# A change to a kernel

A Trainium2 kernel in Tile. Each change is traced through the code before it is run; then its result is given, and at the end why.

## The inputs

From the reference program:

~~~python
D_MODEL = 1024
BATCH = 1
SEQ = 512
DEPTH = 2
N_MIXERS = 2
D_FF = 2816
CONV_WIDTH = 3
MLSTM_HEADS = 4
MLSTM_QK_DIM = D_MODEL // 2 // MLSTM_HEADS
MLSTM_V_DIM = D_MODEL // MLSTM_HEADS
MLSTM_CHUNK = 64
MLSTM_IN_DIM = 2 * MLSTM_HEADS * MLSTM_QK_DIM + 2 * MLSTM_HEADS * MLSTM_V_DIM + 2 * MLSTM_HEADS
NORM_EPS = 1e-6
kernel_name = "hybrid_shortconv_mlstm_macaron"
_drawn_inputs = setup_inputs
def setup_inputs(seed: int = 0) -> dict:
    key = jax.random.key(seed)
    ks = jax.random.split(key, 20)
    D, F = D_MODEL, D_FF
    n_conv = (DEPTH + 1) // 2
    n_ml = DEPTH // 2
    nrm = lambda k, shape, scale: jax.random.normal(k, shape, jnp.float32) * scale
    forget_bias = jnp.linspace(3.0, 6.0, MLSTM_HEADS, dtype=jnp.float32)
    b_gates = jnp.concatenate([
        nrm(ks[10], (n_ml, MLSTM_HEADS), 0.1),
        forget_bias[None, :] + nrm(ks[11], (n_ml, MLSTM_HEADS), 0.1)], axis=-1)
    return {
        "x": nrm(ks[0], (BATCH, SEQ, D), 1.0),
        "norm_g": 1.0 + nrm(ks[1], (DEPTH, 3, D), 0.02),
        "ffn_w_gate": nrm(ks[2], (DEPTH, 2, D, F), D ** -0.5),
        "ffn_w_up": nrm(ks[3], (DEPTH, 2, D, F), D ** -0.5),
        "ffn_w_down": nrm(ks[4], (DEPTH, 2, F, D), F ** -0.5),
        "conv_w_in": nrm(ks[5], (n_conv, D, 3 * D), D ** -0.5),
        "conv_w": nrm(ks[6], (n_conv, CONV_WIDTH, D), CONV_WIDTH ** -0.5),
        "conv_w_out": nrm(ks[7], (n_conv, D, D), D ** -0.5),
        "mlstm_w_in": nrm(ks[8], (n_ml, D, MLSTM_IN_DIM), D ** -0.5),
        "mlstm_b_gates": b_gates,
        "mlstm_head_norm": 1.0 + nrm(ks[12], (n_ml, MLSTM_HEADS, MLSTM_V_DIM), 0.02),
        "mlstm_w_out": nrm(ks[9], (n_ml, D, D), D ** -0.5),
        "final_norm_g": 1.0 + nrm(ks[13], (D,), 0.02),
    }
def setup_inputs(seed=0):
    import zlib
    import numpy as np
    out = dict(_drawn_inputs(seed))
    spreads = {}
    factors = {}
    for name, (base, spread) in spreads.items():
        noise = np.random.default_rng([zlib.crc32(name.encode()), seed]).standard_normal(out[name].shape)
        drawn = base * np.exp(spread * noise) if base else spread * noise
        out[name] = __import__('jax').numpy.asarray(drawn.astype(out[name].dtype))
    for name, factor in factors.items():
        out[name] = (out[name] * factor).astype(out[name].dtype)
    return out
~~~

## The kernel

This version passes the check below. Parts that the changes do not touch are left out, as marked.

~~~python
from contextlib import ExitStack
import concourse.bass as bass
import concourse.tile as tile
from concourse import mybir
from concourse._compat import with_exitstack
F32 = mybir.dt.float32
F32R = mybir.dt.float32r
I32 = mybir.dt.int32
AF = mybir.ActivationFunctionType
ALU = mybir.AluOpType
P = 128
S = 512
NT = S // P
D = 1024
KD = D // P
FF = 2816
NF = FF // P
NH = 4
DQK = 128
DV = 256
EPS = 1e-6
CB = 8
VW = DV + 2
VP = (NH * DV + 8) // 3
C_G = 0
C_CW = 48
C_HN = 72
C_BG = 80
# ... lines 29 to 37 stand in the diff
    PSUM = bass.MemoryType.PSUM
# ... lines 39 to 46 stand in the diff
    mmp = ctx.enter_context(tc.tile_pool(name="mmp", bufs=6, space=PSUM))
    smp = ctx.enter_context(tc.tile_pool(name="smp", bufs=2, space=PSUM))
    prm = const.tile([P, C_END], F32, name="prm")
    ident = const.tile([P, P], F32, name="ident")
    tri = const.tile([P, P], F32, name="tri")
    ones = const.tile([P, P], F32, name="ones")
    avg = const.tile([P, 1], F32, name="avg")
    avgr = const.tile([P, P], F32R, name="avgr")
    def gcol(idx, d):
        return prm[:, C_G + idx * KD + d : C_G + idx * KD + d + 1]
# ... lines 57 to 103 stand in the diff
            fetch()
        return loaded[pos["chunk"]]
    def next_block():
        if pos["left"] == 0:
            pos["cur"] = next_chunk()
            pos["left"] = CB
        b = CB - pos["left"]
        pos["left"] -= 1
        wh, wl = pos["cur"]
        return wh[:, b * P : (b + 1) * P], wl[:, b * P : (b + 1) * P]
    def mm3(ps, lh, ll, rh, rl, first, last):
        nc.tensor.matmul(ps, lhsT=lh, rhs=rh, start=first, stop=False)
        nc.tensor.matmul(ps, lhsT=lh, rhs=rl, start=False, stop=False)
        nc.tensor.matmul(ps, lhsT=ll, rhs=rh, start=False, stop=last)
    def group(ps, hs, ls, n):
        for k in range(n):
            wh, wl = next_block()
            mm3(ps, wh, wl, hs[k], ls[k], k == 0, k == n - 1)
    def blk(name, p=P, n=S):
        return blkp.tile([P, 516], F32, tag="blk", name=name)[:p, :n]
    def split(src, name, n=S, p=P):
        h = blkp.tile([P, 516], F32R, tag="blk", name=f"{name}h")[:p, :n]
        l = blkp.tile([P, 516], F32R, tag="blk", name=f"{name}l")[:p, :n]
        nc.scalar.copy(h, src)
        nc.vector.tensor_tensor(l, src, f32(h), op=ALU.subtract)
        return h, l
    def rsqrt(y, t, xm, x, n=None):
# ... lines 131 to 133 left out
        nc.vector.tensor_scalar(
            y.bitcast(I32), t.bitcast(I32), -1.0, float(0x5F3759DF), op0=ALU.mult, op1=ALU.add
        )
        nc.vector.tensor_scalar_mul(xm, x, -0.5)
        for _ in range(3):
            nc.vector.tensor_tensor(t, y, y, op=ALU.mult)
            nc.vector.tensor_tensor(t, t, xm, op=ALU.mult)
            nc.vector.scalar_tensor_tensor(y, t, 1.5, y, op0=ALU.add, op1=ALU.mult)
    def rsqrt_small(x, n, name):
        y, t, xm = (
            sml.tile([P, n], F32, tag=f"rs_{k}", name=f"{name}_{k}") for k in "ytm"
        )
        rsqrt(y, t, xm, x)
        return y
    class Norm:
# ... lines 149 to 168 stand in the diff
            if d == 0:
                self.ss = sml.tile([P, S], F32, tag="ss", bufs=1, name=f"ss{self.idx}")
                if self.idx == 0:
                    nc.gpsimd.tensor_tensor(self.ss, h, h, op=ALU.mult)
                else:
                    nc.scalar.activation(self.ss, h, AF.Square)
            else:
                sq = tmp.tile([P, S], F32, tag="sq", name=f"sq{self.idx}_{d}")
                nc.scalar.activation(sq, h, AF.Square)
                eng = nc.gpsimd if self.idx == 0 else nc.vector
                eng.tensor_tensor(self.ss, self.ss, sq, op=ALU.add)
        def stats(self):
            n = self.idx
            sh = tmp.tile([P, S], F32R, tag="t1", name=f"sh{n}")
            sl = tmp.tile([P, S], F32R, tag="t2", name=f"sl{n}")
            nc.scalar.copy(sh, self.ss)
            nc.vector.tensor_tensor(sl, self.ss, f32(sh), op=ALU.subtract)
            ps = smp.tile([P, 512], F32, tag="sm", name=f"st{n}")
# ... lines 187 to 194 stand in the diff
            ps = smp.tile([P, 512], F32, tag="sm", name="rcp")
            for t in range(NT):
                nc.tensor.matmul(
                    ps[:, t : t + 1], lhsT=self.rb[0:1, t * P : (t + 1) * P],
                    rhs=ones[0:1, 0:1], start=True, stop=True,
                )
            self.rcol = sml.tile([P, NT], F32, tag="rcol", bufs=1, name="rcol")
# ... lines 202 to 250 stand in the diff
        nc.sync.dma_start(gb, a["g_last"].rearrange("p (h c) -> p h c", h=2))
# ... lines 252 to 257 stand in the diff
                for j in range(0, P, 32):
                    nc.vector.transpose(
                        zt[j : j + 32, :, d * P + i : d * P + i + 32], r[i : i + 32, :, j : j + 32]
                    )
        def product(y, t, k, w):
            wh, wl = w
            kk = (k % 2) * W
# ... lines 265 to 271 stand in the diff
            zo = zg[:, t, :] if hf else o
            sq = tmp.tile([P, S], F32, tag="sq", name=f"fsq{hf}_{t}")
            n = W // 2 if hf else W
# ... lines 275 to 281 stand in the diff
            nc.vector.tensor_tensor(zo, o, gb[:, hf, :], op=ALU.mult)
            z[hf][t] = zo
            if hf == 0:
                nc.vector.tensor_scalar(
                    ss[:, t, 0:1], ss[:, t, 0:1], -0.5 / D, -0.5 * EPS, op0=ALU.mult, op1=ALU.add
                )
                if t == NT - 1:
                    nc.scalar.activation(warm, ss[:, t, 0:1], AF.Sqrt, scale=-2.0)
        def store(t):
            xm, y0, t1 = (
                sml.tile([P, 1], F32, tag=f"rl_{k}", name=f"rl{k}{t}") for k in "xyt"
            )
            for c in (1, 2):
                nc.vector.scalar_tensor_tensor(
                    xm, ss[:, t, c : c + 1], -0.5 / D, ss[:, t, 0:1] if c == 1 else xm,
                    op0=ALU.mult, op1=ALU.add,
                )
            nc.scalar.activation(y0, xm, AF.Sqrt, scale=-2.0)
            nc.vector.reciprocal(y0, y0)
            nc.vector.scalar_tensor_tensor(t1, y0, xm, y0, op0=ALU.mult, op1=ALU.mult)
            nc.vector.scalar_tensor_tensor(y0, t1, 1.5, y0, op0=ALU.add, op1=ALU.mult)
            nc.scalar.activation(z[0][t], z[0][t], AF.Copy, scale=y0)
            nc.vector.tensor_scalar_mul(z[1][t], z[1][t], y0)
            for hf in (1, 0):
                (nc.scalar if hf == 0 else nc.sync).dma_start(
                    out[t * P : (t + 1) * P, hf * W : (hf + 1) * W], z[hf][t]
                )
# ... lines 309 to 321 stand in the diff
        late = [next_chunk() for _ in range(LATE)]
        for t in range(NT):
            for k in range(NF - 2 * LATE, NF):
                product(Y[t], t, k, late[k // 2 - NF // 2])
            gather(1, t, Y[t])
            store(t)
    def conv_mixer(norm, nxt):
        ph, pl = [None] * KD, [None] * KD
        def epilogue(i, C, H, B):
            w = lambda k: prm[:, C_CW + k * KD + i : C_CW + k * KD + i + 1]
            c1 = tmp.tile([P, S], F32, tag="t1", name=f"cc_{i}")
            h1 = tmp.tile([P, S], F32, tag="t2", name=f"ch_{i}")
            u = blkp.tile([P, 516], F32, tag="blk", name=f"cu_{i}")
            nc.vector.memset(u[:, 0:2], 0.0)
            nc.vector.tensor_tensor(c1, C, norm.rb, op=ALU.mult)
            nc.vector.tensor_tensor(h1, H, norm.rb, op=ALU.mult)
            nc.vector.tensor_tensor(u[:, 2 : 2 + S], c1, h1, op=ALU.mult)
            nc.vector.tensor_scalar_mul(c1, u[:, 0:S], w(0))
            for k in (1, 2):
                nc.vector.scalar_tensor_tensor(
                    c1, u[:, k : k + S], w(k), c1, op0=ALU.mult, op1=ALU.add
                )
            nc.vector.tensor_tensor(h1, B, norm.rb, op=ALU.mult)
            nc.vector.tensor_tensor(h1, h1, c1, op=ALU.mult)
            ph[i], pl[i] = split(h1, f"cp_{i}")
        for i in range(KD):
            C = psum(f"C_{i}")
            group(C, norm.xh, norm.xl, KD)
            H = psum(f"H_{i}")
            group(H, norm.xh, norm.xl, KD)
            if i == 0:
                norm.stats()
            B = psum(f"B_{i}")
            group(B, norm.xh, norm.xl, KD)
            epilogue(i, C, H, B)
        for d in range(KD):
            Y = psum(f"CY_{d}")
            group(Y, ph, pl, KD)
            nc.vector.tensor_tensor(res[d], Y, res[d], op=ALU.add)
            nxt(d)
    def mlstm_mixer(norm, nxt):
        xh, xl = norm.xh, norm.xl
        sig = [None] * 8
        ph, pl = [None] * 8, [None] * 8
        vh = [blkp.tile([P, 2, VW], F32R, tag="blk", name=f"vh{n}") for n in range(2 * NT)]
        vl = [blkp.tile([P, 2, VW], F32R, tag="blk", name=f"vl{n}") for n in range(2 * NT)]
# ... lines 368 to 371 left out
        def values(piece):
            V = [psum(f"V{piece}_{t}") for t in range(NT)]
            for c in range(4):
                wh, wl = next_chunk()
                if piece == 0 and c == 2:
                    norm.stats()
                for t in range(NT):
                    ts = slice(t * P, (t + 1) * P)
# ... lines 380 to 387 left out
        def values_out(piece, V):
            for t in range(NT):
                r = norm.rcol[:, t : t + 1]
                lo = piece * VP - 8
                for hd in range(NH):
# ... lines 393 to 396 left out
                    n, cs = (hd // 2) * NT + t, slice(b - hd * DV, e - hd * DV)
# ... lines 398 to 402 left out
        def osig(*ii):
            fins = []
            for i in ii:
                O = psum(f"O_{i}")
# ... lines 407 to 411 left out
                o1 = tmp.tile([P, S], F32, tag="t1", name=f"o1_{i}")
# ... lines 413 to 418 left out
        norm.columns()
        z = sml.tile([P, NT, 8], F32, tag="z", bufs=1, name="z")
        for t in range(NT):
            nc.vector.scalar_tensor_tensor(
                z[:, t, :], V0[t][:, 0:8], norm.rcol[:, t : t + 1], prm[:, C_BG : C_BG + 8],
                op0=ALU.mult, op1=ALU.add,
# ... lines 425 to 427 left out
        zi, zf = z[:, :, 0:NH], z[:, :, NH : 2 * NH]
        def sm16(name):
            return sml.tile([P, NT, NH], F32, tag=name, bufs=1, name=name)
        e, q, lf, s2 = sm16("lg_e"), sm16("lg_q"), sm16("lg_f"), sm16("lg_s")
        nc.vector.scalar_tensor_tensor(e, zf, -1.0, zf, op0=ALU.mult, op1=ALU.max)
        nc.scalar.activation(e, e, AF.Exp, scale=-1.0)
        nc.vector.tensor_scalar_add(q, e, 2.0)
        nc.vector.reciprocal(q, q)
        nc.vector.tensor_tensor(e, e, q, op=ALU.mult)
        nc.vector.tensor_tensor(s2, e, e, op=ALU.mult)
        nc.vector.tensor_scalar(q, s2, 2.0 / 17.0, 2.0 / 15.0, op0=ALU.mult, op1=ALU.add)
        for c in (13, 11, 9, 7, 5, 3):
            nc.vector.tensor_tensor(q, q, s2, op=ALU.mult)
            nc.vector.tensor_scalar_add(q, q, 2.0 / c)
        nc.vector.tensor_tensor(q, q, s2, op=ALU.mult)
        nc.vector.scalar_tensor_tensor(q, q, 2.0, e, op0=ALU.add, op1=ALU.mult)
        nc.vector.scalar_tensor_tensor(lf, zf, 0.0, q, op0=ALU.min, op1=ALU.subtract)
        Mx = cols = sel = ar = mr = None
        def gate_rows():
            nonlocal Mx, sel, ar, mr
            rows = {}
            for nm, src in (("ig", zi), ("lfr", lf)):
                rp = smp.tile([P, 512], F32, tag="sm", name=f"rp_{nm}")
                for t in range(NT):
                    nc.tensor.matmul(
                        rp[0:NH, t * P : (t + 1) * P], lhsT=src[:, t, :], rhs=ident,
                        start=True, stop=True,
                    )
# ... lines 456 to 462 stand in the diff
            for h in range(NH):
                nc.gpsimd.affine_select(
                    out=sel[:, h, :], in_=ones[0:NH, :], compare_op=ALU.is_equal, fill=0.0,
                    base=-h, pattern=[[0, P]], channel_multiplier=1,
                )
            nc.vector.tensor_tensor_scan(Fc, row1, lfr, 0.0, op0=ALU.mult, op1=ALU.add)
            nc.vector.tensor_tensor(ar, ig, Fc, op=ALU.subtract)
            nc.vector.tensor_tensor_scan(Mx, ar, ar, 0.0, op0=ALU.max, op1=ALU.max)
            nc.vector.tensor_tensor_scan(mr, lfr, ig, 0.0, op0=ALU.add, op1=ALU.max)
            nc.scalar.activation(mr, mr, AF.Exp, scale=-1.0)
            Mx = split(Mx, "Mx", p=NH)
        def gate_columns():
            nonlocal cols
            cp = smp.tile([P, 512], F32, tag="sm", name="cp")
            for n, src in enumerate((ar, mr)):
                for t in range(NT):
                    c0 = n * 16 + t * NH
                    nc.tensor.matmul(
                        cp[:, c0 : c0 + NH], lhsT=src[:, t * P : (t + 1) * P],
                        rhs=ident[0:NH, 0:NH], start=True, stop=True,
                    )
            cols = sml.tile([P, 2, NT, NH], F32, tag="cols", bufs=1, name="cols")
            nc.vector.tensor_copy(
                cols, cp[:, :32].rearrange("p (n t h) -> p n t h", n=2, h=NH)
            )
        def qk(hd, between=None):
            o = []
            for nm, sc in (("q", 1.0), ("k", DQK ** -0.5)):
                Q = psum(f"{nm}{hd}")
                group(Q, xh, xl, KD)
                if nm == "q" and between:
                    between()
                q1 = tmp.tile([P, S], F32, tag="t2", name=f"{nm}s{hd}")
                nc.vector.scalar_tensor_tensor(
                    q1, Q, sc, norm.rb, op0=ALU.mult, op1=ALU.mult
                )
                o.append(split(q1, f"{nm}{hd}"))
            return o
        def scores(hd, qs):
            (qh, ql), (kh, kl) = qs
# ... lines 503 to 509 stand in the diff
                for x in "hl"
            ]
            where = [(0, 0), (1, 0), (2, 0), (1, 384)]
            PT = []
            for j in range(NT):
                n = S - j * P
                js = slice(j * P, (j + 1) * P)
                ps = psum(f"S{hd}_{j}")[:, :n]
                mm3(ps, kh[:, js], kl[:, js], qh[:, j * P :], ql[:, j * P :], True, True)
                w = tmp.tile([P, S], F32, tag="t1", name=f"w{hd}_{j}")[:, :n]
                nc.vector.tensor_scalar(
                    w, mbs[:, j * P :], cols[:, 0, j, hd : hd + 1], 0.0,
                    op0=ALU.subtract, op1=ALU.max,
                )
                nc.scalar.activation(w, w, AF.Exp, scale=-1.0)
                nc.vector.tensor_tensor(w[:, :P], w[:, :P], tri, op=ALU.mult)
                nc.vector.tensor_tensor(w, ps, w, op=ALU.mult)
                b, c0 = where[j]
                h, l = big[0][b][:, c0 : c0 + n], big[1][b][:, c0 : c0 + n]
                nc.scalar.copy(h, w)
                nc.vector.tensor_tensor(l, w, f32(h), op=ALU.subtract)
                PT.append((h, l))
            return PT
        def attend(hd, PT):
            hf, hh = hd // 2, hd % 2
            ss = sml.tile([P, NT], F32, tag="hss", name=f"hss{hd}")
            hq = []
            for i in range(NT):
                ps = psum(f"N{hd}_{i}")
                for j in range(i + 1):
                    cs = slice((i - j) * P, (i - j + 1) * P)
                    mm3(
                        ps[:, :VW], PT[j][0][:, cs], PT[j][1][:, cs],
                        vh[hf * NT + j][:, hh, :], vl[hf * NT + j][:, hh, :], j == 0, j == i,
                    )
                dn = sml.tile([P, 1], F32, tag="dn", name=f"dn{hd}_{i}")
                den = ps[:, DV : DV + 1]
# ... lines 547 to 555 left out
                sq = tmp.tile([P, S], F32, tag="sq", name=f"hsq{hd}_{i}")
# ... lines 557 to 566 left out
        def turn(hd, hq):
            for c in range(2):
                vc = hd * 2 + c
                tp = smp.tile([P, 512], F32, tag="sm", name=f"T{hd}_{c}")
                for i in range(NT):
                    nc.tensor.transpose(
                        out=tp[:, i * P : (i + 1) * P],
                        in_=hq[i][:, c * P : (c + 1) * P],
                        identity=ident,
                    )
                o = tmp.tile([P, S], F32, tag="t2", name=f"ho{hd}_{c}")
                nc.vector.scalar_tensor_tensor(
                    o, tp, prm[:, C_HN + vc : C_HN + vc + 1], sig[vc],
                    op0=ALU.mult, op1=ALU.mult,
                )
                ph[vc], pl[vc] = split(o, f"mp{vc}")
# ... lines 583 to 606 left out
        def out_part(Y, blocks, ks):
            for k in ks:
                wh, wl = blocks[k]
# ... lines 610 to 617 left out
        for d in range(KD):
            if d == 0:
                Y = Y0
                out_part(Y, b0, range(6, 8))
            elif d == 1:
                Y = Y1
                out_part(Y, b1, range(6, 8))
            else:
                Y = psum(f"MY_{d}")
                group(Y, ph, pl, KD)
            nc.vector.tensor_tensor(res[d], Y, res[d], op=ALU.add)
            nxt(d)
    res = []
    for d in range(KD):
        r = resp.tile([P, S], F32, tag="res", name=f"res{d}")
        res.append(r)
    nc.vector.memset(ones, 1.0)
    nc.vector.memset(avg, 1.0 / D)
    nc.vector.memset(f32(avgr), 1.0 / D)
# ... lines 637 to 646 left out
    warm = sml.tile([P, 1], F32, tag="warm", bufs=1, name="warm")
    nc.scalar.activation(warm, ones[:, 0:1], AF.Silu)
    wps = smp.tile([P, 512], F32, tag="sm", name="wps")
    for _ in range(WARM):
        nc.tensor.matmul(wps[:, :P], lhsT=avgr, rhs=avgr, start=True, stop=True)
    for step in START:
        if isinstance(step, int):
            nc.sync.dma_start(res[step], a["xT"][step])
        else:
# ... lines 656 to 671 stand in the diff
    mlstm_w_in, mlstm_b_gates, mlstm_head_norm, mlstm_w_out, final_norm_g,
):
    import numpy as np
    import concourse.bacc as bacc
    from concourse.bass_utils import run_bass_kernel_spmd
    def c(t):
# ... lines 678 to 688 stand in the diff
    mw = np.asarray(mlstm_w_in)[0]
    mv = np.concatenate([mw[:, 3072:3080], mw[:, 1024:2048]], axis=1)
    mv = mv.reshape(4, 2, P, 3, VP).transpose(3, 0, 2, 1, 4)
    prm = np.concatenate(
        [
            np.asarray(norm_g).reshape(6 * KD, P).T,
            np.asarray(conv_w)[0].reshape(3 * KD, P).T,
            np.asarray(mlstm_head_norm)[0].reshape(8, P).T,
            np.broadcast_to(np.asarray(mlstm_b_gates)[0][None, :], (P, 8)),
# ... lines 698 to 711 stand in the diff
        "m_qk": cols(mw[:, 0:1024], 8),
        "m_v": c(mv).reshape(3, 4, P, 2 * VP),
        "m_o": cols(mw[:, 2048:3072], 8),
        "m_out": cols(np.asarray(mlstm_w_out)[0], KD),
    }
    nc = bacc.Bacc("TRN2", target_bir_lowering=False, num_devices=1)
    arrays, aps = {}, {}
    for name, arr in ins.items():
        arrays[f"in_{name}"] = arr
        aps[name] = nc.dram_tensor(
            f"in_{name}", arr.shape, mybir.dt.from_np(arr.dtype), kind="ExternalInput"
        ).ap()
    out = nc.dram_tensor("out_y", (S, D), F32, kind="ExternalOutput").ap()
    with tile.TileContext(nc) as tc:
        trunk_kernel(tc, aps, out)
    r = run_bass_kernel_spmd(nc, [arrays], core_ids=[0])
    return np.ascontiguousarray(np.asarray(r.results[0]["out_y"]).reshape(1, S, D))
~~~

## The check

Each version is built for the chip and then run in the instruction-level simulator with its race detector on. The run must end, and the outputs must be finite and agree with the reference within bounds. A version can fail by a data race, a semaphore race, a deadlock, NaN or inf, wrong values, a read of memory that it has not written, or a refusal by the build. The simulator fills memory that was never written with NaN and refuses most reads of bytes that still belong to an earlier tile. Tile gives a tile its slot at its first write; tiles of one tag take their slots in the order in which the code first writes them, while other ready work may be reordered; a deadlock over slots is found when the kernel is built.

## Change 1, to the kernel above

~~~diff
--- before.py
+++ after.py
@@ -29,9 +29,13 @@
 C_END = 88
 WARM = 18
 START = [
-    0, (0, 0), (1, 0), 1, (2, 0), (3, 0), 2, 3,
-    (0, 1), (1, 1), 4, (2, 1), (3, 1), 5, 6, 7,
+    0, (0, 0), (1, 0), 1, (0, 1), (1, 1), 2, 3,
+    (2, 0), (3, 0), 4, 5, (2, 1), (3, 1), 6, 7,
 ]
+NU = NF // 2
+GROUPS = ((0, 6), (6, NU))
+HT = S // 2
+KH = KD // 2
 @with_exitstack
 def trunk_kernel(ctx: ExitStack, tc: tile.TileContext, a: dict, out: bass.AP):
     nc = tc.nc
@@ -39,8 +43,8 @@
     const = ctx.enter_context(tc.tile_pool(name="const", bufs=1))
     resp = ctx.enter_context(tc.tile_pool(name="resp", bufs=KD))
     xp = ctx.enter_context(tc.tile_pool(name="xp", bufs=1))
-    blkp = ctx.enter_context(tc.tile_pool(name="blkp", bufs=45))
-    rawp = ctx.enter_context(tc.tile_pool(name="rawp", bufs=4))
+    blkp = ctx.enter_context(tc.tile_pool(name="blkp", bufs=41))
+    rawp = ctx.enter_context(tc.tile_pool(name="rawp", bufs=1))
     wp = ctx.enter_context(tc.tile_pool(name="wp", bufs=4))
     tmp = ctx.enter_context(tc.tile_pool(name="tmp", bufs=2))
     sml = ctx.enter_context(tc.tile_pool(name="sml", bufs=2))
@@ -57,47 +61,97 @@
     def f32(t):
         return t.bitcast(F32)
     stream = []
+    def plain(ap):
+        stream.append((None, [ap]))
+    def fast_unit(l, j, u, last):
+        b11, b12, b21, b22 = (a["w_gu"][l, j, u, n] for n in range(4))
+        x, y = ("x", l, j, u), ("y", l, j, u)
+        first_of_group = u in [g[0] for g in GROUPS] or (l, j, u) == (0, 0, 1)
+        stream.append((x, [b22, b12]))
+        stream.append((y, [b11]))
+        if first_of_group:
+            plain(b21)
+        else:
+            plain(a["w_gu"][l, j, u - 1, 3])
+        stream.append((x, [b11]))
+        if not first_of_group:
+            plain(b21)
+        stream.append((y, [b12]))
+        stream.append((x, [b21]))
+        if last:
+            plain(b22)
     for l in range(2):
         for j in range(2):
-            for f in range(NF):
-                stream.append(a["w_gate"][l, j, f])
-                stream.append(a["w_up"][l, j, f])
-            for c in range(NF):
-                stream.append(a["w_last"][c] if (l, j) == (1, 1) else a["w_down"][l, j, c])
+            for g, (u0, u1) in enumerate(GROUPS):
+                for u in range(u0, u1):
+                    if (l, j, u) == (0, 0, 0):
+                        for n in range(4):
+                            plain(a["w_gu"][l, j, u, n])
+                    else:
+                        fast_unit(l, j, u, u == u1 - 1)
+                if (l, j, g) == (1, 1, 1):
+                    for c in range(2 * (u1 - u0)):
+                        plain(a["w_last"][c])
+                else:
+                    for c in range(2 * u0, 2 * u1):
+                        plain(a["w_down"][l, j, c])
             if j == 0 and l == 0:
                 for i in range(KD):
                     for part in (1, 2, 0):
-                        stream.append((a["c_in"][i, part]))
+                        plain((a["c_in"][i, part]))
                 for d in range(KD):
-                    stream.append((a["c_out"][d]))
+                    plain((a["c_out"][d]))
             if j == 0 and l == 1:
                 O = lambda *ii: [a["m_o"][i] for i in ii]
                 QK = lambda h: [a["m_qk"][h], a["m_qk"][4 + h]]
                 V = lambda p: [a["m_v"][p, c] for c in range(4)]
-                stream += V(0) + O(0, 1) + QK(0) + QK(1) + QK(2) + V(1)
-                stream += O(2, 3) + V(2) + QK(3) + O(4, 5) + O(6, 7)
+                for ap in (
+                    V(0) + O(0, 1) + QK(0) + QK(1) + QK(2) + V(1)
+                    + O(2, 3) + V(2) + QK(3) + O(4, 5) + O(6, 7)
+                ):
+                    plain(ap)
                 for d in range(KD):
-                    stream.append(a["m_out"][d])
+                    plain(a["m_out"][d])
     loaded = []
-    pos = {"chunk": -1, "left": 0}
+    pos = {"chunk": -1, "left": 0, "plain": 0}
     LOOK = 3
+    RAW = {"rx": 2, "ry": 1, "rz": 2}
+    chains = {}
+    def raw_tile(tag, n):
+        return rawp.tile([P, CB * P], F32, tag=tag, bufs=RAW[tag], name=f"{tag}{n}")
     def fetch():
         n = len(loaded)
-        w = stream[n].shape[-1]
-        raw = rawp.tile([P, CB * P], F32, tag="raw", name=f"raw{n}")[:, :w]
+        key, aps = stream[n]
+        w = aps[0].shape[-1]
+        if key is None:
+            near = any(k is not None for k, _ in stream[max(0, n - 5) : n + 6])
+            if near:
+                tag = "rz"
+            else:
+                tag = ("rz", "rx", "rz", "rx", "ry")[pos["plain"] % 5]
+                pos["plain"] += 1
+            raw = raw_tile(tag, n)[:, :w]
+            nc.sync.dma_start(raw, aps[0])
+        else:
+            if key not in chains:
+                chains[key] = raw_tile("r" + key[0], n)
+                nc.sync.dma_start(chains[key], aps[0])
+                aps = aps[1:]
+            raw = chains[key]
+            for ap in aps:
+                nc.gpsimd.dma_start(raw, ap, accum_op=ALU.add)
         wh = wp.tile([P, CB * P], F32R, tag="wh", name=f"wh{n}")[:, :w]
         wl = wp.tile([P, CB * P], F32R, tag="wl", name=f"wl{n}")[:, :w]
-        nc.sync.dma_start(raw, stream[n])
         nc.scalar.copy(wh, raw)
         nc.vector.tensor_tensor(wl, raw, f32(wh), op=ALU.subtract)
         loaded.append((wh, wl))
     first = {}
     def fetch_half(n, hf):
         if hf == 0:
-            first[n] = rawp.tile([P, CB * P], F32, tag="raw", name=f"raw{n}")
+            first[n] = raw_tile(("rx", "rx", "rz", "rz")[n], n)
         hs = slice(hf * S, hf * S + S)
         first[n, hf] = first[n][:, hs]
-        nc.sync.dma_start(first[n, hf], stream[n][:, hs])
+        nc.sync.dma_start(first[n, hf], stream[n][1][0][:, hs])
     def next_chunk():
         pos["chunk"] += 1
         while len(loaded) < min(len(stream), pos["chunk"] + 1 + LOOK):
@@ -149,20 +203,85 @@
         def __init__(self, idx):
             self.idx = idx
             self.xh, self.xl = [None] * KD, [None] * KD
+            self.xg = [None] * KD
             self.ss = None
+            self.sp = {}
+        def operands(self):
+            self.xhl = [xp.tile([P, KD, S], F32R, tag=f"x{x}", name=f"x{x}{self.idx}") for x in "hl"]
         def scaled(self, d):
             h = res[d]
             g = gcol(self.idx, d)
             if d == 0:
-                self.xhl = [xp.tile([P, KD, S], F32R, tag=f"x{x}", name=f"x{x}{self.idx}") for x in "hl"]
+                self.operands()
             xh, xl = (x[:, d, :] for x in self.xhl)
             nc.scalar.activation(xh, h, AF.Copy, scale=g)
             nc.vector.scalar_tensor_tensor(
                 xl, h, g, f32(xh), op0=ALU.mult, op1=ALU.subtract
             )
             self.xh[d], self.xl[d] = xh, xl
+        def gained(self, d):
+            self.xg[d] = blk(f"xg{self.idx}_{d}")
+            nc.scalar.activation(
+                self.xg[d], res[d], AF.Copy, scale=gcol(self.idx, d)
+            )
+        def kept(self, d, n=S):
+            if d == 0:
+                self.operands()
+            xh, xl = (x[:, d, :n] for x in self.xhl)
+            nc.scalar.copy(xh, self.xg[d][:, :n])
+            nc.vector.tensor_tensor(xl, self.xg[d][:, :n], f32(xh), op=ALU.subtract)
+            self.xh[d], self.xl[d] = xh, xl
+        def pair(self, kb, which):
+            if (kb, which) not in self.sp:
+                self.sp[kb, which] = [
+                    blkp.tile([P, 516], F32R, tag="blk", name=f"s{which}{x}{self.idx}_{kb}")[:, :S]
+                    .rearrange("p (a t) -> p a t", a=2)
+                    for x in "hl"
+                ]
+            return self.sp[kb, which]
+        def between_tokens(self, kb):
+            x = self.xg[kb]
+            s = tmp.tile([P, S], F32, tag="sq", name=f"s3_{self.idx}_{kb}")[:, :HT]
+            nc.vector.tensor_tensor(s, x[:, :HT], x[:, HT:], op=ALU.subtract)
+            h, l = (t[:, 1, :] for t in self.pair(kb, 1))
+            nc.scalar.copy(h, s)
+            nc.vector.tensor_tensor(l, s, f32(h), op=ALU.subtract)
+        def between_features(self, kb):
+            x, y = self.xg[kb], self.xg[kb + KH]
+            s = tmp.tile([P, S], F32, tag="t1", name=f"s5_{self.idx}_{kb}")
+            s = s.rearrange("p (a t) -> p a t", a=2)
+            q = tmp.tile([P, S], F32, tag="t2", name=f"s4_{self.idx}_{kb}")[:, :HT]
+            nc.vector.tensor_tensor(s[:, 0, :], y[:, HT:], x[:, HT:], op=ALU.subtract)
+            nc.vector.scalar_tensor_tensor(
+                s[:, 1, :], s[:, 0, :], -1.0, x[:, :HT], op0=ALU.mult, op1=ALU.subtract
+            )
+            nc.vector.scalar_tensor_tensor(
+                q, s[:, 1, :], -1.0, y[:, :HT], op0=ALU.mult, op1=ALU.subtract
+            )
+            h, l = self.pair(kb, 0)
+            nc.scalar.copy(h, s)
+            nc.vector.tensor_tensor(l, s, f32(h), op=ALU.subtract)
+            h, l = (t[:, 0, :] for t in self.pair(kb, 1))
+            nc.scalar.copy(h, q)
+            nc.vector.tensor_tensor(l, q, f32(h), op=ALU.subtract)
+        def operand(self, name, kb):
+            if name in ("11", "12", "22"):
+                d = kb + (name[1] == "2") * KH
+                ts = slice(HT, S) if name[0] == "2" else slice(0, HT)
+                return [x[:, d, ts] for x in self.xhl]
+            which, n = {"s5": (0, 0), "s2": (0, 1), "s4": (1, 0), "s3": (1, 1)}[name]
+            return [t[:, n, :] for t in self.pair(kb, which)]
         def feed(self, d):
             self.scaled(d)
+            self.square(d)
+        def feed_fast(self, d):
+            self.gained(d)
+            if d < KH:
+                self.kept(d, HT)
+                self.between_tokens(d)
+            else:
+                self.kept(d)
+                self.between_features(d - KH)
             self.square(d)
         def square(self, d):
             h = res[d]
@@ -187,8 +306,7 @@
             nc.tensor.matmul(ps, lhsT=avgr, rhs=sh, start=True, stop=False)
             nc.tensor.matmul(ps, lhsT=avgr, rhs=sl, start=False, stop=True)
             self.rb = sml.tile([P, S], F32, tag="rb", bufs=1, name=f"rb{n}")
-            t = tmp.tile([P, S], F32, tag="sq", name=f"rt{n}")
-            xm = tmp.tile([P, S], F32, tag="sq", name=f"rx{n}")
+            t, xm = blk(f"rt{n}"), blk(f"rx{n}")
             nc.vector.tensor_scalar_add(self.ss, ps, EPS)
             rsqrt(self.rb, t, xm, self.ss)
         def columns(self):
@@ -202,49 +320,116 @@
             nc.vector.tensor_copy(self.rcol, ps[:, :NT])
     def psum(name):
         return mmp.tile([P, 512], F32, tag="mm", name=name)
+    def fast_product(ps, norm, name, first=False, last=False):
+        wh, wl = next_chunk()
+        for kb in range(KH):
+            xh, xl = norm.operand(name, kb)
+            for f in range(2):
+                o = ps[:, f * HT : (f + 1) * HT]
+                c = slice((kb * 2 + f) * P, (kb * 2 + f + 1) * P)
+                st = first and kb == 0 and f == 0
+                en = last and kb == KH - 1
+                nc.tensor.matmul(o, lhsT=wh[:, c], rhs=xh, start=st, stop=False, skip_group_check=True)
+                nc.tensor.matmul(o, lhsT=wh[:, c], rhs=xl, start=False, stop=False, skip_group_check=True)
+                nc.tensor.matmul(o, lhsT=wl[:, c], rhs=xh, start=False, stop=en, skip_group_check=True)
     def ffn(tag, norm, nxt):
         ph, pl = [None] * NF, [None] * NF
-        def epilogue(f, G, U):
-            gs = tmp.tile([P, S], F32, tag="t1", name=f"gs{tag}_{f}")
-            us = tmp.tile([P, S], F32, tag="t2", name=f"us{tag}_{f}")
-            nc.vector.tensor_tensor(gs, G, norm.rb, op=ALU.mult)
-            nc.scalar.activation(gs, gs, AF.Silu)
-            nc.vector.tensor_tensor(us, U, norm.rb, op=ALU.mult)
-            nc.vector.tensor_tensor(us, us, gs, op=ALU.mult)
-            ph[f], pl[f] = split(us, f"p{tag}_{f}")
-        f0 = 0
-        if tag == "a":
-            ps = [psum(f"{x}a_{f}") for f in range(2) for x in "GU"]
+        def two(t):
+            return t.rearrange("p (f t) -> p f t", f=2)
+        def rb(n):
+            return norm.rb[:, None, n * HT : (n + 1) * HT].to_broadcast([P, 2, HT])
+        def tok(pt, n):
+            return pt[:, :, n * HT : (n + 1) * HT]
+        def late(u, A, g1, pt):
+            fast_product(A, norm, "s4", last=True)
+            nc.vector.scalar_tensor_tensor(
+                tok(pt, 0), two(A), -1.0, two(g1), op0=ALU.mult, op1=ALU.mult
+            )
+            for f in range(2):
+                ph[2 * u + f], pl[2 * u + f] = split(pt[:, f, :], f"p{tag}_{2 * u + f}")
+        def gate(g, n):
+            nc.vector.tensor_tensor(two(g), two(g), rb(n), op=ALU.mult)
+            nc.scalar.activation(g, g, AF.Silu)
+        def unit(u, pend, stats):
+            B = psum(f"B{tag}_{u}")
+            fast_product(B, norm, "s3", first=True)
+            p7 = tmp.tile([P, S], F32, tag="sq", name=f"p7{tag}_{u}")
+            nc.scalar.copy(p7, B)
+            A = psum(f"A{tag}_{u}")
+            fast_product(A, norm, "11", first=True)
+            s1 = tmp.tile([P, S], F32, tag="t1", name=f"s1{tag}_{u}")
+            nc.scalar.copy(s1, A)
+            C = psum(f"C{tag}_{u}")
+            def with12():
+                fast_product(C, norm, "12", first=True, last=True)
+                nc.vector.tensor_tensor(s1, C, s1, op=ALU.add)
+            def with2():
+                u2 = tmp.tile([P, S], F32, tag="t2", name=f"u2{tag}_{u}")
+                fast_product(A, norm, "s2")
+                nc.scalar.copy(u2, A)
+                return u2
+            if pend:
+                late(*pend)
+                u2 = with2()
+                with12()
+            else:
+                with12()
+                u2 = with2()
+            if stats:
+                norm.stats()
+            gate(s1, 0)
+            fast_product(A, norm, "s5")
+            nc.vector.scalar_tensor_tensor(p7, A, -1.0, p7, op0=ALU.mult, op1=ALU.subtract)
+            fast_product(B, norm, "22", last=True)
+            nc.vector.tensor_tensor(u2, B, u2, op=ALU.add)
+            gate(u2, 1)
+            pt = sml.tile([P, 2, S], F32, tag="pt", bufs=1, name=f"pt{tag}_{u}")
+            nc.vector.tensor_tensor(tok(pt, 1), two(p7), two(u2), op=ALU.mult)
+            return u, A, s1, pt
+        def first_unit():
+            ps = [psum(f"{x}a_{f}") for x in "GU" for f in range(2)]
             for k in range(KD):
                 for n in range(4):
-                    wh, wl = (w[:, (k % 4) * P : (k % 4 + 1) * P] for w in first[n, k // 4])
+                    w = first[2 * (k // KH) + n // 2, k % KH // 2]
+                    c = (k % 2 * 2 + n % 2) * P
+                    wh, wl = (x[:, c : c + P] for x in w)
                     mm3(ps[n], wh, wl, norm.xh[k], norm.xl[k], k == 0, k == KD - 1)
                 if k == 5:
+                    for kb in range(KH):
+                        norm.between_tokens(kb)
                     for d in range(KD):
                         norm.square(d)
                     norm.stats()
-            epilogue(0, ps[0], ps[1])
-            epilogue(1, ps[2], ps[3])
-            f0 = 2
-        for f in range(f0, NF):
-            G = psum(f"G{tag}_{f}")
-            group(G, norm.xh, norm.xl, KD)
-            U = psum(f"U{tag}_{f}")
-            group(U, norm.xh, norm.xl, KD)
-            if f == 0:
-                norm.stats()
-            epilogue(f, G, U)
-        if nxt is None:
-            finish(ph, pl)
-            return
-        for d in range(KD):
-            Y = psum(f"Y{tag}_{d}")
-            group(Y, ph, pl, NF)
-            nc.vector.scalar_tensor_tensor(
-                res[d], Y, 0.5, res[d], op0=ALU.mult, op1=ALU.add
-            )
-            nxt(d)
-    def finish(ph, pl):
+            for f in range(2):
+                G, U = ps[f], ps[2 + f]
+                gs = tmp.tile([P, S], F32, tag="t1", name=f"gs{tag}_{f}")
+                us = tmp.tile([P, S], F32, tag="t2", name=f"us{tag}_{f}")
+                nc.vector.tensor_tensor(gs, G, norm.rb, op=ALU.mult)
+                nc.scalar.activation(gs, gs, AF.Silu)
+                nc.vector.tensor_tensor(us, U, gs, op=ALU.mult)
+                ph[f], pl[f] = split(us, f"p{tag}_{f}")
+            for kb in range(KH):
+                norm.between_features(kb)
+        for g, (u0, u1) in enumerate(GROUPS):
+            pend = None
+            for u in range(u0, u1):
+                if tag == "a" and u == 0:
+                    first_unit()
+                else:
+                    pend = unit(u, pend, u == 0)
+            late(*pend)
+            if nxt is None and g == 1:
+                finish(norm, ph, pl, 2 * u0)
+                return
+            for d in range(KD):
+                Y = psum(f"Y{tag}{g}_{d}")
+                group(Y, ph[2 * u0 : 2 * u1], pl[2 * u0 : 2 * u1], 2 * (u1 - u0))
+                y = tmp.tile([P, S], F32, tag="t1", name=f"y{tag}{g}_{d}")
+                nc.vector.scalar_tensor_tensor(y, Y, 0.5, norm.rb, op0=ALU.mult, op1=ALU.mult)
+                nc.vector.tensor_tensor(res[d], y, res[d], op=ALU.add)
+                if g == 1:
+                    nxt(d)
+    def finish(norm, ph, pl, k0):
         W = D // 2
         xl = xp.tile([P, KD, W], F32, tag="xl", name="gz")
         gb, zg = xl[:, 0:2, :], xl[:, 2 : 2 + NT, :]
@@ -252,6 +437,9 @@
         zt = xp.tile([P, NT, D], F32, tag="xh", name="z")
         z = [[zt[:, t, hf * W : (hf + 1) * W] for t in range(NT)] for hf in range(2)]
         ss = sml.tile([P, NT, 3], F32, tag="fss", bufs=1, name="fss")
+        norm.columns()
+        half = sml.tile([P, NT], F32, tag="half", bufs=1, name="half")
+        nc.vector.tensor_scalar_mul(half, norm.rcol, 0.5)
         def turn(d):
             r = res[d].rearrange("p (t c) -> p t c", t=NT)
             for i in range(0, P, 32):
@@ -265,7 +453,7 @@
             ts = slice(t * P, (t + 1) * P)
             mm3(
                 y, ph[k][:, ts], pl[k][:, ts], wh[:, kk : kk + W], wl[:, kk : kk + W],
-                k == 0, k == NF - 1,
+                k == k0, k == NF - 1,
             )
         def gather(hf, t, y):
             o = z[hf][t]
@@ -275,7 +463,7 @@
             for c in range(0, W, n):
                 cs = slice(c, c + n)
                 nc.vector.scalar_tensor_tensor(
-                    o[:, cs], y[:, cs], 0.5, o[:, cs], op0=ALU.mult, op1=ALU.add
+                    o[:, cs], y[:, cs], half[:, t : t + 1], o[:, cs], op0=ALU.mult, op1=ALU.add
                 )
                 q = hf + (c > 0)
                 nc.scalar.activation(sq[:, cs], o[:, cs], AF.Square, accum_out=ss[:, t, q : q + 1])
@@ -309,13 +497,13 @@
         for hf in range(2):
             Y = [psum(f"Yl{hf}_{t}") for t in range(NT)]
             LATE = 4 if hf else 0
-            for c in range(NF // 2 - LATE):
+            for c in range(k0 // 2, NF // 2 - LATE):
                 w = next_chunk()
                 for k in (2 * c, 2 * c + 1):
                     for t in range(NT):
                         product(Y[t], t, k, w)
-                    if hf == 0 and 2 <= k < 2 + KD:
-                        turn(k - 2)
+                    if hf == 0 and k0 + 2 <= k < k0 + 2 + KD:
+                        turn(k - k0 - 2)
             if hf == 0:
                 for t in range(NT):
                     gather(0, t, Y[t])
@@ -456,7 +644,9 @@
                 rows[nm] = blk(nm, NH)
                 nc.scalar.copy(rows[nm], rp[0:NH, :])
             ig, lfr = rows["ig"], rows["lfr"]
-            Fc, ar, Mx, mr, row1 = (blk(x, NH) for x in ("Fc", "ar", "Mx", "mr", "row1"))
+            Fc, Mx, row1 = (blk(x, NH) for x in ("Fc", "Mx", "row1"))
+            pt = sml.tile([P, 2, S], F32, tag="pt", bufs=1, name="armr")
+            ar, mr = pt[:NH, 0, :], pt[:NH, 1, :]
             nc.gpsimd.memset(row1, 1.0)
             sel = blkp.tile([P, 516], F32R, tag="blk", name="sel")[:NH, :S]
             sel = sel.rearrange("p (h c) -> p h c", h=NH)
@@ -503,7 +693,7 @@
             mb = smp.tile([P, 512], F32, tag="sm", name=f"mb{hd}")
             nc.tensor.matmul(mb, lhsT=sel[:, hd, :], rhs=Mx[0], start=True, stop=False)
             nc.tensor.matmul(mb, lhsT=sel[:, hd, :], rhs=Mx[1], start=False, stop=True)
-            mbs = blk(f"mbs{hd}")
+            mbs = tmp.tile([P, S], F32, tag="sq", name=f"mbs{hd}")
             nc.scalar.copy(mbs, mb)
             big = [
                 [blkp.tile([P, 516], F32R, tag="blk", name=f"P{x}{hd}_{n}") for n in range(3)]
@@ -656,16 +846,17 @@
             fetch_half(*step)
     for step in START:
         if isinstance(step, int):
-            n[0].scaled(step)
+            n[0].gained(step)
+            n[0].kept(step)
         else:
             first[step] = split(first[step], "fw{}{}".format(*step))
     loaded += [None] * 4
     pos["chunk"] = 3
     ffn("a", n[0], n[1].feed)
-    conv_mixer(n[1], n[2].feed)
-    ffn("b", n[2], n[3].feed)
+    conv_mixer(n[1], n[2].feed_fast)
+    ffn("b", n[2], n[3].feed_fast)
     ffn("c", n[3], n[4].feed)
-    mlstm_mixer(n[4], n[5].feed)
+    mlstm_mixer(n[4], n[5].feed_fast)
     ffn("d", n[5], None)
 def kernel(
     x, norm_g, ffn_w_gate, ffn_w_up, ffn_w_down, conv_w_in, conv_w, conv_w_out,
@@ -678,11 +869,14 @@
         return np.ascontiguousarray(t, dtype=np.float32)
     def cols(w, n):
         return c(np.asarray(w).reshape(KD, P, n, P).transpose(2, 1, 0, 3)).reshape(n, P, CB * P)
-    def ups(w):
-        w = np.asarray(w).reshape(2, 2, KD, P, NF, P)
-        return c(w.transpose(0, 1, 4, 3, 2, 5)).reshape(2, 2, NF, P, CB * P)
+    def quarters(w):
+        w = np.asarray(w).reshape(2, 2, 2, KH, P, NU, 2, P)
+        return w.transpose(0, 1, 5, 2, 4, 3, 6, 7).reshape(2, 2, NU, 2, P, CB * P)
     def downs(w):
         w = np.asarray(w).reshape(2, 2, NF, P, KD, P).transpose(0, 1, 4, 2, 3, 5)
+        w = np.concatenate(
+            [w[:, :, :, 2 * u0 : 2 * u1].reshape(2, 2, -1, P, P) for u0, u1 in GROUPS], axis=2
+        )
         w = w.reshape(2, 2, NF, CB, P, P).transpose(0, 1, 2, 4, 3, 5)
         return c(w).reshape(2, 2, NF, P, CB * P)
     cin = np.asarray(conv_w_in)[0].reshape(KD, P, 3, KD, P).transpose(3, 2, 1, 0, 4)
@@ -698,14 +892,16 @@
         ],
         axis=1,
     )
-    wl = np.asarray(ffn_w_down)[1, 1].reshape(NF // 2, 2, P, 2, D // 2).transpose(3, 0, 2, 1, 4)
+    NL = NU - GROUPS[1][0]
+    wl = np.asarray(ffn_w_down)[1, 1, -NL * 2 * P :]
+    wl = wl.reshape(NL, 2, P, 2, D // 2).transpose(3, 0, 2, 1, 4)
+    gate, up = quarters(ffn_w_gate), quarters(ffn_w_up)
     ins = {
         "xT": c(np.asarray(x)[0].T).reshape(KD, P, S),
         "prm": c(prm),
-        "w_gate": ups(ffn_w_gate),
-        "w_up": ups(ffn_w_up),
+        "w_gu": c(np.stack([gate, up], axis=4)).reshape(2, 2, NU, 4, P, CB * P),
         "w_down": downs(ffn_w_down),
-        "w_last": c(wl).reshape(NF, P, D),
+        "w_last": c(wl).reshape(2 * NL, P, D),
         "g_last": c(np.broadcast_to(np.asarray(final_norm_g)[None, :], (P, D))),
         "c_in": c(cin).reshape(KD, 3, P, CB * P),
         "c_out": cols(np.asarray(conv_w_out)[0], KD),
~~~

### Trace

1. Hunks in order.
- Constants: START reordered; NU=11, GROUPS=((0,6),(6,11)), HT=256, KH=4.
- Pools: `blkp` 45 to 41; `rawp` gets tags rx 2, ry 1, rz 2.
- Stream: `(key, aps)` entries, with `fast_unit` chains x and y summed by `nc.gpsimd.dma_start(..., accum_op=ALU.add)`.
- Norm: `xg`, `sp`, `kept`, `between_*`, `operand`, `feed_fast`; `rt`/`rx` move to blk.
- FFN: seven-product units, `first_unit`, two down-projection groups with `norm.rb` applied late.
- `finish`: k0=12 and `half`.
- mLSTM: `ar`, `mr` into tag pt; `mbs` into sq.
- Host: quartered gate/up, regrouped `w_down`, shortened `w_last`.

2. Weight layout. `quarters` yields (l, j, NU, khalf, P, KH·f·P), and `np.stack(axis=4)` places gate/up after khalf, so n = 2·khalf + gu. Hence b11 and b12 are gate and up of features 0-511; b21 and b22 those of 512-1023. Columns run (kb·2+f)·128, which is `c` in `fast_product`. In `first_unit`, `first[2*(k//KH)+n//2, k%KH//2]` with `c=(k%2*2+n%2)*P` reads the same layout: k=5, n=3 gives chunk 3, half 0, columns 384-511, meaning kb=1, f=1. Consistent.

3. Does the algebra close? s3=A11-A21, s5=A22-A21, s2=-s5-A11, s4=-s2-A12. Bank B holds s3(b22+b12); bank A holds A11·b11, then adds s2(b22+b12+b11), s5(b11+b12), s4·b22.
- Gate, tokens 0: C + s1 = A12·b21 + A11·b11.
- Gate, tokens 1: B + u2. b11 gives A22+A11+s2=A21; b12 gives s3+A22+s2=0; b21 gives A22; b22 cancels as b12 does.
- Up, tokens 1: -A-p7. b11: -A11-s2-s5=0. b12: -s2-s5-s3=A21. b22: -s2-s3=A22.
- Up, tokens 0: -A after s4. b12: -s2-s5=A11. b22: -s2-s4=A12.
All four are right.

4. Does stream order match consumption? A group's first unit consumes x, y, b21 (`with12`), x, y, x. A later unit consumes x, y, the previous b22 (`late`), x, b21, y, x. `fast_unit` emits exactly these, `(0, 0, 1)` counts as a first because `first_unit` leaves `pend=None`, and the last unit's trailing b22 feeds `late(*pend)`. Down chunks: 8·12/8=12 and 8·10/8=10, so `pos["left"]` is zero at each switch back to `next_chunk`.

5. Can an accumulating DMA overrun a reader? Chain x is written by sync, then accumulated by gpsimd; before the next accumulate, `nc.scalar.copy(wh, raw)` and the subtract read it. The Trainium skill's DMA page warns that an accumulate reads its destination and writes later, with only the completion semaphore ordering it. Every access goes through the one tile `chains[key]`, so the tracked RAW, WAR and WAW edges supply those waits. Issue from gpsimd is the required path for accumulation, and both ends are fp32.

6. Raw slots. ry has one slot: the next unit's b11 waits until y's second split has read it, which is earlier work. x has two slots. Plain chunks within five entries of a chain use rz, so a plain tile does not squeeze an open chain. `fetch_half` takes two rx and two rz, matching their counts. No cycle appears.

7. PSUM. `st` is true only for kb=0, f=0 of the first product. The Trainium skill's PSUM page says this clears the bits of the whole 2 KiB bank, so f=1's first matmul, start=False, overwrites; later ones add. Mid-group reads such as `nc.scalar.copy(u2, A)` leave the bits alone, and tile dependencies order them. That page allows a synchronised mid-group read. In code order a unit's live banks are A(prev), B, A and then B, A, C: three of six. Each VectorE operation names one PSUM input.

8. tmp slots. s1 (t1) lives until `late` in the next unit: s1 and s1' are two of two. At u=0 `stats` adds sh in t1 and sl in t2 beside s1 and u2, again two each; both are dead before unit 1. `rt`/`rx` moved to blk, so p7 in sq is not squeezed out. pt has one slot: unit u+1 writes it after `late(u)` and its splits have been issued, with no dependence backwards.

9. blk count. sp is 16 for the whole FFN and group 0 adds 24: 40 of 41, with `stats`' two needed only at u=0. Group 1's splits come after the group-0 Y matmuls free 24. In ffn b, `n[3].feed_fast` runs over 20 live p tiles: after d=3 four xg and eight pair tiles make 32; d=4 peaks at 35; d=7 ends at 36. Start of ffn a: 16 fw + 8 xg + 8 pairs + 2 + 4 = 38, then the fw tiles are released by finished matmuls before the last pairs need them.
Does mLSTM still fit in 41? Three long-lived tiles left blk against four slots removed; the old 45 was needed by the FFN's 44. The scheduling lines are left out, so the total cannot be formed. A head-3 estimate from printed tiles is 8 v, 3 sel/Mx, 12 p, 2 sig, 4 qk, 6 PT, perhaps 4 hq: about 39.

10. SBUF bytes. blk rows pad from 2064 to 2080: -4·2080=-8320. rawp: +4096. pt: +4096. half: at most +32. Net is -96, so the space does not grow.

11. First writes and scaling. `kept(d, HT)` for d<4 leaves xh[:, d, 256:] unwritten; `operand` reads "12" and "22" only at d≥4, and "11" only below HT. `first_unit` reads full rows, but norm 0 calls `kept(step)` with n=S. The up product lacks rb; `Y*0.5*norm.rb` restores it per token, and in `finish` `half` from `rcol` does so on partitions. The next norm's rb is first written after these reads.

12. `finish`: k runs 12-21, `turn` covers k=14..21, eight turns. For hf=1, c=6 and then four late chunks, with late[-4..-1]. `w_last` takes the last 1280 rows, ten chunks in all. Group 0 of ffn d is added to res before any turn.

13. mLSTM moves. `armr` takes pt between ffn c and ffn d. mbs holds one of two sq slots through `scores`; `attend` takes the other or waits. `norm.rb[:, None, ...].to_broadcast` is a stride-0 SBUF read; nothing printed argues against its form.

14. Forecast: no fault was found. The riskiest new access is the accumulate into a raw tile still being split, closed by `raw = chains[key]` staying one tracked tile. The residual risk is the blk count in the unprinted mLSTM lines. The version should pass.

Verdict before the run: it passes the check (chance of passing: 79 in 100).

### Result

The version passed the check. It also gave the right result on a Trainium2 chip.

## Why change 1 passed

A near version deadlocked:

~~~text
DeadlockException: Deadlock detected!
Tile rx1_129 (needed by I-130, InstDMACopy from kernel.py::154) is waiting for a slot of tag 'rx' of pool 'rawp' (bufs=1); all of that tag's slots are held by rx0_127.
Tile rz6_458 (needed by I-459, InstDMACopy from kernel.py::134) is waiting for a slot of tag 'rz' of pool 'rawp' (bufs=2); all of that tag's slots are held by rz2_136, rz3_138.
Tile ry11_593 (needed by I-594, InstDMACopy from kernel.py::138) is waiting for a slot of tag 'ry' of pool 'rawp' (bufs=1); all of that tag's slots are held by ry5_452.
If the tiles on a line above must be live at the same time, raise bufs= for their tag or give some of them another tag.
[cut]
~~~

From that version to this one:

~~~diff
--- before.py
+++ after.py
@@ -44,5 +44,5 @@
     resp = ctx.enter_context(tc.tile_pool(name="resp", bufs=KD))
     xp = ctx.enter_context(tc.tile_pool(name="xp", bufs=1))
-    blkp = ctx.enter_context(tc.tile_pool(name="blkp", bufs=43))
+    blkp = ctx.enter_context(tc.tile_pool(name="blkp", bufs=41))
     rawp = ctx.enter_context(tc.tile_pool(name="rawp", bufs=1))
     wp = ctx.enter_context(tc.tile_pool(name="wp", bufs=4))
@@ -116,5 +116,5 @@
     pos = {"chunk": -1, "left": 0, "plain": 0}
     LOOK = 3
-    RAW = {"rx": 1, "ry":1, "rz": 2}
+    RAW = {"rx": 2, "ry": 1, "rz": 2}
     chains = {}
     def raw_tile(tag, n):
@@ -307,6 +307,5 @@
             nc.tensor.matmul(ps, lhsT=avgr, rhs=sl, start=False, stop=True)
             self.rb = sml.tile([P, S], F32, tag="rb", bufs=1, name=f"rb{n}")
-            t = tmp.tile([P, S], F32, tag="sq", name=f"rt{n}")
-            xm = tmp.tile([P, S], F32, tag="sq", name=f"rx{n}")
+            t, xm = blk(f"rt{n}"), blk(f"rx{n}")
             nc.vector.tensor_scalar_add(self.ss, ps, EPS)
             rsqrt(self.rb, t, xm, self.ss)
@@ -646,5 +645,7 @@
                 nc.scalar.copy(rows[nm], rp[0:NH, :])
             ig, lfr = rows["ig"], rows["lfr"]
-            Fc, ar, Mx, mr, row1 = (blk(x, NH) for x in ("Fc", "ar", "Mx", "mr", "row1"))
+            Fc, Mx, row1 = (blk(x, NH) for x in ("Fc", "Mx", "row1"))
+            pt = sml.tile([P, 2, S], F32, tag="pt", bufs=1, name="armr")
+            ar, mr = pt[:NH, 0, :], pt[:NH, 1, :]
             nc.gpsimd.memset(row1, 1.0)
             sel = blkp.tile([P, 516], F32R, tag="blk", name="sel")[:NH, :S]
@@ -693,5 +694,5 @@
             nc.tensor.matmul(mb, lhsT=sel[:, hd, :], rhs=Mx[0], start=True, stop=False)
             nc.tensor.matmul(mb, lhsT=sel[:, hd, :], rhs=Mx[1], start=False, stop=True)
-            mbs = blk(f"mbs{hd}")
+            mbs = tmp.tile([P, S], F32, tag="sq", name=f"mbs{hd}")
             nc.scalar.copy(mbs, mb)
             big = [
~~~

The tightest place is the start. `fetch_half` opens a raw tile on the first half and writes the second half later, with tags `("rx", "rx", "rz", "rz")[n]`. In START, `(0, 0), (1, 0)` come before `(0, 1)`, so chunks 0 and 1 must both hold an `rx` tile at once. The line that allows it is `RAW = {"rx": 2, "ry": 1, "rz": 2}`.

The near version had `"rx": 1`. Its message says that `rx1_129`, needed by a DMA copy, waits for `rx` with bufs=1, held by `rx0_127`. From the code, `rx0` is free only after the split of its second half. That split writes `blk` tiles that come after those of `split(first[1, 0])`, and the latter needs `rx1`. Tiles of one tag are first written in code order, so the waits likely close a ring there; the message names the holder and the waiter, not this path.

The `rz6_458` and `ry11_593` lines likely follow. `rz2` and `rz3` are split later in the same START order. `ry5` must also serve chunk 8, which comes after x-chain chunks 4 and 7, and those need `rx` too.

The rule that decides the case comes from the code and the message: a tag needs a slot for each tile that is live at once.

The trace in hindsight. The forecast was right. Step 6 decided it: "`fetch_half` takes two rx and two rz, matching their counts". It did not work out the ring that one `rx` slot makes, and step 14 called the accumulate the riskiest access.

Step 9 says "d=4 peaks at 35; d=7 ends at 36". The 35 is right for d=4 but is not the peak of the feed, and the 36 is false. Over 20 live p tiles, with two xg freed after each pair, the count is 35 at d=4, 36 at d=5 and 37 at d=6. Before d=7's feed, the last Y matmuls have read every p tile, so they no longer count, and d=7 ends at the 16 pair tiles. All of these fit 41.

Step 9's mLSTM figure of about 39 rested on left-out lines; the result settles that 41 slots suffice. Step 13's unproved `to_broadcast` form is settled too.

To carry over. When a raw tile is filled in two halves that interleave with another tile's halves, count the tiles of its tag that are open at once against `bufs`, and follow the first-write order of the tag that receives the splits.
